# A change to a kernel

A Trainium2 kernel in Tile for eight cores. Each change is traced through the code before it is run; then its result is given, and at the end why.

## The inputs

From the reference program:

~~~python
D_MODEL = 1024
BATCH = 1
SEQ = 1024
DEPTH = 1
N_META = 16
D_MIX = D_MODEL
D_SC = D_MIX // 2
D_CF = D_MIX - D_SC
N_GROUPS_SC = 8
N_GROUPS_CF = 8
SC_WIDTH = 3
CF_WIDTH = 31
D_IN = 3 * D_SC + 2 * D_CF
PEER_HEADS = 8
PEER_N_KEYS = 128
PEER_N_EXPERTS = PEER_N_KEYS * PEER_N_KEYS
PEER_D_KEY = 256
PEER_D_HALF = PEER_D_KEY // 2
PEER_TOPK = 16
PEER_CHUNK = 256
EPS = 1e-6
kernel_name = "hymba_conv_peer_block"
_drawn_inputs = setup_float32
def setup_float32(seed: int = 0) -> dict:
    key = jax.random.key(0)
    ks = jax.random.split(key, 20)
    f32 = jnp.float32
    nrm = lambda k, shape, s: (jax.random.normal(k, shape, f32) * s)
    gain = lambda k, shape: 1.0 + 0.02 * jax.random.normal(k, shape, f32)
    return {
        "x": nrm(ks[0], (BATCH, SEQ, D_MODEL), 1.0),
        "meta_tokens": nrm(ks[1], (N_META, D_MODEL), 1.0),
        "norm_mix_g": gain(ks[2], (DEPTH, D_MODEL)),
        "w_in": nrm(ks[3], (DEPTH, D_MODEL, D_IN), D_MODEL ** -0.5),
        "sc_conv_w": nrm(ks[4], (DEPTH, SC_WIDTH, D_SC), SC_WIDTH ** -0.5),
        "cf_conv_w": nrm(ks[5], (DEPTH, CF_WIDTH, D_CF), CF_WIDTH ** -0.5),
        "cf_conv_b": nrm(ks[6], (DEPTH, D_CF), 0.02),
        "cf_ln_g": gain(ks[7], (DEPTH, D_CF)),
        "cf_ln_b": nrm(ks[8], (DEPTH, D_CF), 0.02),
        "out_norm_g_sc": gain(ks[9], (DEPTH, D_SC)),
        "out_norm_g_cf": gain(ks[10], (DEPTH, D_CF)),
        "w_out": nrm(ks[11], (DEPTH, D_MIX, D_MODEL), D_MIX ** -0.5),
        "norm_ffn_g": gain(ks[12], (DEPTH, D_MODEL)),
        "peer_w_q": nrm(ks[13], (DEPTH, D_MODEL, PEER_HEADS * PEER_D_KEY), D_MODEL ** -0.5),
        "peer_sub_keys": nrm(ks[14], (DEPTH, PEER_HEADS, 2, PEER_N_KEYS, PEER_D_HALF), PEER_D_HALF ** -0.5),
        "peer_u": nrm(ks[15], (DEPTH, PEER_N_EXPERTS, D_MODEL), D_MODEL ** -0.5),
        "peer_v": nrm(ks[16], (DEPTH, PEER_N_EXPERTS, D_MODEL), PEER_HEADS ** -0.5),
        "final_norm_g": gain(ks[17], (D_MODEL,)),
    }
def setup_float32(seed=0):
    import zlib
    import numpy as np
    out = dict(_drawn_inputs(seed))
    spreads = {}
    factors = {'cf_ln_g': 8.695,
     'cf_ln_b': 9.595,
     'out_norm_g_sc': 10.845,
     'out_norm_g_cf': 9.925,
     'norm_ffn_g': 10.172,
     'final_norm_g': 8.335}
    for name, (base, spread) in spreads.items():
        noise = np.random.default_rng([zlib.crc32(name.encode()), seed]).standard_normal(out[name].shape)
        drawn = base * np.exp(spread * noise) if base else spread * noise
        out[name] = __import__('jax').numpy.asarray(drawn.astype(out[name].dtype))
    for name, factor in factors.items():
        out[name] = (out[name] * factor).astype(out[name].dtype)
    return out
def setup_inputs():
    return {k: jnp.asarray(v).astype(jnp.bfloat16) for k, v in setup_float32(0).items()}
~~~

## The kernel

This version passes the check below. Lines that stand in the diff are not repeated here, as marked.

~~~python
from concourse import mybir
import concourse.bass as bass
from concourse.masks import make_identity
from concourse.kernels.custom_comms import mesh
BF = mybir.dt.bfloat16
F32 = mybir.dt.float32
U32 = mybir.dt.uint32
Alu = mybir.AluOpType
Act = mybir.ActivationFunctionType
AX = mybir.AxisListType
CORES = ("core_a", "core_b", "hbm")
G8 = [list(range(8))]
KB = 1024
EPS = 1e-6
NCH = 4
TC = 32
NCAND = 112
def input_shard_spec():
    return {"peer_u": (None, CORES, None), "peer_v": (None, CORES, None)}
def kernel(tc, ins, outs):
# ... lines 21 to 27 stand in the diff
        tc.sbuf_pool(name="big", bufs=1) as big,
        tc.psum_pool(name="psum", bufs=1) as pp,
    ):
        def S(shape, dt, name, bufs=1):
            return sm.tile(shape, dt, name=name, bufs=bufs)
        def B(shape, dt, name, kb):
            return big.tile(shape, dt, name=name, offset=int(kb * KB))
        def MM(name="mm"):
            return pp.tile([128, 512], F32, name=name, tag="mm", bufs=4)
        def TP(name="tp"):
            return pp.tile([128, 8, 128], BF, name=name, tag="tp", bufs=2)
        def CV(name="cv"):
            return pp.tile([128, 512], F32, name=name, tag="cv", bufs=2)
        xo = S([128, 1024], BF, "xo")
        nc.sync.dma_start(out=xo[:], in_=ins["x"][0, bass.ds(pid * 128, 128), :])
        ha = B([32, 1024], BF, "ha", 122)
        hb = B([32, 1024], BF, "hb", 124)
        nc.vector.memset(ha[:], 0.0)
        nc.vector.memset(hb[:], 0.0)
        nc.sync.dma_start(out=ha[:], in_=ins["x"][0, bass.ds((pid * 128 + 992) % 1024, 32), :],
# ... lines 48 to 62 stand in the diff
            nc.sync.dma_start(out=Win[g0][:], in_=ins["w_in"][0, :, g0:g0 + 512].rearrange("(k p) c -> p k c", p=128))
            if i == 1:
                cb = B([1, 512], BF, "cb", 127.5)
                nc.sync.dma_start(out=cb[:], in_=ins["cf_conv_b"][:, :])
                lng = B([128, 512], BF, "lng", 130)
# ... lines 68 to 82 stand in the diff
        mhalf = S([128, 1], F32, "mhalf")
# ... lines 84 to 89 stand in the diff
            nc.vector.tensor_scalar(out=t[p0:p1, :], in0=ms, scalar1=scale, scalar2=eps, op0=Alu.mult, op1=Alu.add)
            nc.gpsimd.tensor_tensor(out=r[p0:p1, :], in0=t[p0:p1, :], in1=mhalf[p0:p1, :], op=Alu.pow)
            return r
        junk = B([128, 1024], F32, "junk", 146)
        ssx = S([128, 1], F32, "ssx")
        nc.scalar.activation(out=junk[:], in_=xo[:], func=Act.Square, accum_out=ssx[:])
        halo = B([32, 1024], BF, "halo", 132)
        nc.vector.tensor_tensor(out=halo[:], in0=ha[:], in1=hb[:], op=Alu.add)
        ssh = S([128, 1], F32, "ssh")
        junk2 = B([32, 1024], F32, "junk2", 142)
        nc.scalar.activation(out=junk2[:], in_=halo[:], func=Act.Square, accum_out=ssh[0:32, :])
# ... lines 101 to 111 stand in the diff
        hn = B([32, 1024], BF, "hn", 136)
        nc.vector.tensor_scalar(out=xn[:], in0=xo[:], scalar1=rx[:], scalar2=None, op0=Alu.mult)
        rh = rstd_of(ssh[0:32, :], 0, 32, "rh", 1.0 / 1024, EPS)
        nc.vector.tensor_scalar(out=hn[:], in0=halo[:], scalar1=rh[0:32, :], scalar2=None, op0=Alu.mult)
        hnT = B([128, 8, 160], BF, "hnT", 138)
        t1 = TP()
        for k in range(8):
            nc.tensor.transpose(t1[:, k, :], xn[:, k * 128:(k + 1) * 128], ident[:])
        nc.vector.tensor_tensor(out=hnT[:, :, 32:160], in0=t1[:],
                                in1=vT[:, 0:8].unsqueeze(2).broadcast_to([128, 8, 128]), op=Alu.mult)
        t2 = TP()
        for k in range(8):
            nc.tensor.transpose(t2[:, k, 0:32], hn[:, k * 128:(k + 1) * 128], ident[0:32, 0:32])
        nc.vector.tensor_tensor(out=hnT[:, :, 0:32], in0=t2[:, :, 0:32],
                                in1=vT[:, 0:8].unsqueeze(2).broadcast_to([128, 8, 32]), op=Alu.mult)
        diag = B([128, 136, 128], BF, "diag", 40)
        dcf = diag[:, 0:124, :].rearrange("p (j c) n -> p j c n", c=4)
        wcf = wT[:, 0:124].rearrange("p (j c) -> p j c", c=4)
        def pool_taps(o, w, n):
# ... lines 131 to 150 stand in the diff
            for k in range(8):
# ... lines 152 to 158 stand in the diff
            pg.append(proj(2048, (2 * half, 2 * half + 1)))
            th.append(B([128, 320], F32, f"th{half}", 146 + 2 * half))
            nc.scalar.activation(out=th[half][:], in_=pg[half][:, 0:320], func=Act.Tanh, scale=0.5)
            act_taps(1 + half)
        act_taps(3)
        dve_taps(0)
        dve_taps(1)
        for half in range(2):
            pa = proj(1536, (2 * half, 2 * half + 1))
# ... lines 168 to 173 stand in the diff
            for j in range(31):
                nc.tensor.matmul(pcf[:, ct * 128:(ct + 1) * 128], lhsT=ucf[:, ct, 2 + j:130 + j], rhs=diag[:, j * 4 + ct, :],
                                 start=False, stop=j == 30)
        bst = S([128, 6], F32, "bst")
        bag = S([128, 2], F32, "bag")
        nc.vector.bn_stats(out=bst[:], in_=pcf[:])
        nc.vector.bn_aggr(out=bag[:], in_=bst[:])
        rln = rstd_of(bag[:, 1:2], 0, 128, "rln", 1.0, EPS)
        z = B([128, 512], F32, "z", 162)
        nc.vector.tensor_scalar(out=z[:], in0=pcf[:], scalar1=bag[:, 0:1], scalar2=rln[:], op0=Alu.subtract, op1=Alu.mult)
        nc.vector.tensor_tensor(out=z[:], in0=z[:], in1=lng[:], op=Alu.mult)
        nc.vector.tensor_tensor(out=z[:], in0=z[:], in1=lnb[:], op=Alu.add)
# ... lines 186 to 200 stand in the diff
        yn = B([128, 1024], BF, "yn", 160)
        nc.scalar.activation(out=tz[:], in_=z[:], func=Act.Square, accum_out=scf[:])
        rcf = rstd_of(scf[:], 0, 128, "rcf", 1.0 / 512, 4 * EPS)
        nc.vector.tensor_scalar(out=yn[:, 512:1024], in0=z[:], scalar1=rcf[:], scalar2=None, op0=Alu.mult)
        pbg = MM("pbg")
        for k in range(8):
            nc.tensor.matmul(pbg[:], lhsT=hnT[:, k, 32:160], rhs=Win[512][:, k, :], start=k == 0, stop=k == 7)
        bgs = B([128, 512], F32, "bgs", 156)
        nc.scalar.copy(out=bgs[:], in_=pbg[:])
# ... lines 210 to 216 stand in the diff
        ssc = S([128, 1], F32, "ssc")
        nc.scalar.activation(out=bgs[:], in_=ysc[:], func=Act.Square, accum_out=ssc[:])
        yT = B([128, 8, 128], BF, "yT", 166)
        def y_T(hf):
            t3 = TP()
            for k in range(4):
                nc.tensor.transpose(t3[:, k, :], yn[:, (4 * hf + k) * 128:(4 * hf + k + 1) * 128], ident[:])
            nc.vector.tensor_tensor(out=yT[:, 4 * hf:4 * hf + 4, :], in0=t3[:, 0:4, :],
                                    in1=vT[:, 8 + 4 * hf:12 + 4 * hf].unsqueeze(2).broadcast_to([128, 4, 128]), op=Alu.mult)
# ... lines 226 to 237 stand in the diff
            for hf in range(2):
                nc.tensor.matmul(ph[hf][:], lhsT=yT[:, k, :], rhs=Wout[:, k, hf * 512:(hf + 1) * 512], start=k == 4, stop=False)
        y_T(0)
        ss2 = S([128, 2], F32, "ss2")
        junk3 = B([128, 1024], F32, "junk3", 146)
        for hf in range(2):
            for k in range(4):
                nc.tensor.matmul(ph[hf][:], lhsT=yT[:, k, :], rhs=Wout[:, k, hf * 512:(hf + 1) * 512], start=False, stop=k == 3)
            nc.vector.tensor_tensor(out=h[:, hf * 512:(hf + 1) * 512], in0=xo[:, hf * 512:(hf + 1) * 512], in1=ph[hf][:], op=Alu.add)
            nc.scalar.activation(out=junk3[:, hf * 512:(hf + 1) * 512], in_=h[:, hf * 512:(hf + 1) * 512], func=Act.Square,
                                 accum_out=ss2[:, hf:hf + 1])
        ss2s = S([128, 1], F32, "ss2s")
        nc.vector.tensor_tensor(out=ss2s[:], in0=ss2[:, 0:1], in1=ss2[:, 1:2], op=Alu.add)
        r2 = rstd_of(ss2s[:], 0, 128, "r2", 1.0 / 1024, EPS)
# ... lines 252 to 270 stand in the diff
            Wq.append(B([128, 8, 512], BF, f"Wq{g}", 8 * g))
# ... lines 272 to 286 stand in the diff
            nc.vector.tensor_copy(out=sel[:, u, u * 16:u * 16 + 16], in_=ident[:, 0:16])
# ... lines 288 to 308 stand in the diff
                f = g * 4 + i
                for k in range(8):
                    nc.tensor.matmul(pq[:, i * 128:(i + 1) * 128], lhsT=Wq[g][:, k, i * 128:(i + 1) * 128], rhs=h2T[:, k, :],
# ... lines 312 to 323 stand in the diff
                sr = S([128, 128], F32, "sr", bufs=2)
                nc.vector.max(out=v[:, hh, sd, 0:8], in_=s[:, f, :])
                nc.vector.match_replace(out=sr[:], in_to_replace=v[:, hh, sd, 0:8], in_values=s[:, f, :], imm_value=-3.0e38)
# ... lines 327 to 335 stand in the diff
                                in1=v[:, :, 1, :].unsqueeze(2).broadcast_to([128, 8, 4, 16]), op=Alu.add)
        nc.vector.tensor_tensor(out=cand[:, :, 64:112].rearrange("p h (i j) -> p h i j", j=4),
                                in0=v[:, :, 0, 4:16].unsqueeze(3).broadcast_to([128, 8, 12, 4]),
                                in1=v[:, :, 1, 0:4].unsqueeze(2).broadcast_to([128, 8, 12, 4]), op=Alu.add)
        vals = S([128, 8, 16], F32, "vals")
        pos = S([128, 8, 16], U32, "pos")
        for hh in range(8):
            cr = S([128, NCAND], F32, "cr", bufs=2)
            nc.vector.max(out=vals[:, hh, 0:8], in_=cand[:, hh, :])
            nc.vector.match_replace(out=cr[:], in_to_replace=vals[:, hh, 0:8], in_values=cand[:, hh, :], imm_value=-3.0e38)
            nc.vector.max(out=vals[:, hh, 8:16], in_=cr[:])
            nc.vector.max_index(out=pos[:, hh, 0:8], in_max=vals[:, hh, 0:8], in_values=cand[:, hh, :])
            nc.vector.max_index(out=pos[:, hh, 8:16], in_max=vals[:, hh, 8:16], in_values=cr[:])
        ex = S([128, 8, 16], F32, "ex")
        nc.vector.tensor_tensor(out=ex[:], in0=vals[:], in1=vals[:, :, 0:1].broadcast_to([128, 8, 16]), op=Alu.subtract)
        nc.scalar.activation(out=ex[:], in_=ex[:], func=Act.Exp)
        zs = S([128, 8], F32, "zs")
        nc.vector.tensor_reduce(out=zs[:], in_=ex[:], axis=AX.X, op=Alu.add)
        nc.vector.reciprocal(out=zs[:], in_=zs[:])
        gat = S([128, 3, 128], BF, "gat")
        nc.vector.tensor_tensor(out=gat[:, 2, :].rearrange("p (a b) -> p a b", b=16), in0=ex[:],
                                in1=zs[:].unsqueeze(2).broadcast_to([128, 8, 16]), op=Alu.mult)
        posf = pos[:].rearrange("p a b -> p (a b)")
        ri = B([128, 4, 128], U32, "ri", 12)
        rf = B([128, 4, 128], F32, "rf", 14)
        ge = S([128, 128], F32, "ge")
        nc.vector.tensor_scalar(out=ri[:, 0, :], in0=posf, scalar1=4, scalar2=None, op0=Alu.logical_shift_right)
        nc.vector.tensor_scalar(out=ri[:, 1, :], in0=posf, scalar1=15, scalar2=None, op0=Alu.bitwise_and)
        nc.vector.tensor_scalar(out=ri[:, 2, :], in0=posf, scalar1=2, scalar2=None, op0=Alu.logical_shift_right)
        nc.vector.tensor_scalar(out=ri[:, 3, :], in0=posf, scalar1=3, scalar2=None, op0=Alu.bitwise_and)
        nc.vector.tensor_scalar(out=ge[:], in0=posf, scalar1=64.0, scalar2=None, op0=Alu.is_ge)
        nc.vector.tensor_copy(out=rf[:], in_=ri[:])
        nc.vector.scalar_tensor_tensor(out=rf[:, 2, :], in0=rf[:, 2, :], scalar=-12.0, in1=rf[:, 0, :], op0=Alu.add, op1=Alu.subtract)
        nc.vector.tensor_tensor(out=rf[:, 3, :], in0=rf[:, 3, :], in1=rf[:, 1, :], op=Alu.subtract)
        nc.vector.tensor_tensor(out=rf[:, 2:4, :], in0=rf[:, 2:4, :], in1=ge[:].unsqueeze(1).broadcast_to([128, 2, 128]), op=Alu.mult)
        rk = S([128, 2, 128], BF, "rk")
        nc.vector.tensor_tensor(out=rk[:], in0=rf[:, 0:2, :], in1=rf[:, 2:4, :], op=Alu.add)
        idf = S([128, 8, 2, 16], BF, "idf")
        nc.vector.tensor_copy(out=idf[:], in_=idx[:])
        for sd in range(2):
            m1 = B([128, 8, 16, 16], BF, f"m1_{sd}", 4 + 4 * sd)
            nc.vector.tensor_tensor(out=m1[:], in0=io16[:].unsqueeze(1).broadcast_to([128, 8, 16, 16]),
                                    in1=rk[:, sd, :].rearrange("p (h k) -> p h k", k=16).unsqueeze(2).broadcast_to([128, 8, 16, 16]),
                                    op=Alu.is_equal)
            nc.vector.tensor_tensor(out=m1[:], in0=m1[:], in1=idf[:, :, sd, :].unsqueeze(3).broadcast_to([128, 8, 16, 16]), op=Alu.mult)
            n = 8
            while n > 1:
# ... lines 383 to 402 stand in the diff
                nc.vector.tensor_tensor(out=Bm[:], in0=ioE[:], in1=gT[:, 1, tk:tk + 16].unsqueeze(1).broadcast_to([128, 128, 16]), op=Alu.is_equal)
                nc.vector.tensor_tensor(out=Am[:], in0=ioE[:], in1=gT[:, 0, tk:tk + 16].unsqueeze(1).broadcast_to([128, 128, 16]), op=Alu.is_equal)
                nc.vector.tensor_tensor(out=Am[:], in0=Am[:], in1=gT[:, 2, tk:tk + 16].unsqueeze(1).broadcast_to([128, 128, 16]), op=Alu.mult)
                for t in range(0, 16, 4):
                    pG = CV("pG")
                    for u in range(4):
                        nc.tensor.matmul(pG[:, u * 128:(u + 1) * 128], lhsT=Bm[:, :, t + u], rhs=Am[:, :, t + u], start=True, stop=True)
                    tt = q * 16 + t
                    nc.scalar.copy(out=send[:, :, :, tt:tt + 4].rearrange("p s e t -> p t (s e)"),
                                   in_=pG[:].rearrange("p (t e) -> p t e", t=4))
            recv = B([128, 8, 16, TC], BF, f"recv{c}", offs[c])
# ... lines 414 to 420 stand in the diff
            for u in range(2):
# ... lines 422 to 428 stand in the diff
            po = [MM("po0"), MM("po1")]
            for b in range(16):
                for hf in range(2):
                    nc.tensor.matmul(po[hf][:], lhsT=Hs[c][:, b, u, :], rhs=V[b // 4][:, b % 4, hf * 512:(hf + 1) * 512],
# ... lines 433 to 467 stand in the diff
            down(c, 1)
# ... lines 469 to 472 stand in the diff
~~~

## The check

Each version is built for the chip and then run in the instruction-level simulator with its race detector on. The run must end, and the outputs must be finite and agree with the reference within bounds. A version can fail by a data race, a semaphore race, a deadlock, NaN or inf, wrong values, a read of memory that it has not written, or a refusal by the build. The simulator fills memory that was never written with NaN and refuses most reads of bytes that still belong to an earlier tile. Tile gives a tile its slot at its first write; tiles of one tag take their slots in the order in which the code first writes them, while other ready work may be reordered; a deadlock over slots is found when the kernel is built. The race detector takes semaphore waits and drains, with what follows from them, as order. Queue order serves between TensorE's matmuls and transposes, except in the row-tile case below; on another engine it does not order a compute instruction's write after an earlier compute instruction's read, whatever the distance. It also counts as data races, when nothing orders them, two engines on one PSUM bank and 32-partition quadrant, reads included; two matmuls from different row tiles of one tiling mode into one bank and quadrant; and two Pool instructions in which different Q7 cores both read or both write the same 16 partitions, the cores being counted from each operand's start partition. A wait on an engine's compute instruction covers its earlier compute instructions. Most reads of SBUF or PSUM bytes last written under another tensor's name are refused, padding included.

## Change 1, to the kernel above

~~~diff
--- before.py
+++ after.py
@@ -21,7 +21,8 @@
     nc = tc.nc
     out = outs[0]
     pid = nc.sync.partition_id()
-    order = {mybir.EngineType.PE, mybir.EngineType.Activation, mybir.EngineType.DVE, mybir.EngineType.SP}
+    order = {mybir.EngineType.PE, mybir.EngineType.Activation, mybir.EngineType.DVE, mybir.EngineType.SP,
+             mybir.EngineType.Pool}
     with (
         tc.manual_schedule(engines=order),
         tc.sbuf_pool(name="small", bufs=1) as sm,
@@ -48,15 +49,13 @@
                           cond=pid > 0, bounds_check="skip_entire_dma")
         nc.sync.dma_start(out=hb[16:32, :], in_=ins["meta_tokens"][:, :],
                           cond=pid < 1, bounds_check="skip_entire_dma")
-        vecs = B([24, 128], BF, "vecs", 126)
-        nc.scalar.dma_start(out=vecs[0:8, :], in_=ins["norm_mix_g"][0].rearrange("(a b) -> a b", b=128))
+        vec1 = B([8, 128], BF, "vec1", 126)
+        nc.scalar.dma_start(out=vec1[:], in_=ins["norm_mix_g"][0].rearrange("(a b) -> a b", b=128))
         cfw = B([124, 128], BF, "cfw", 126.5)
         nc.scalar.dma_start(out=cfw[:], in_=ins["cf_conv_w"][0].rearrange("k (a b) -> (k a) b", b=128))
         scw = B([12, 128], BF, "scw", 127)
         nc.scalar.dma_start(out=scw[:], in_=ins["sc_conv_w"][0].rearrange("k (a b) -> (k a) b", b=128))
-        nc.scalar.dma_start(out=vecs[8:12, :], in_=ins["out_norm_g_sc"][0].rearrange("(a b) -> a b", b=128))
-        nc.scalar.dma_start(out=vecs[12:16, :], in_=ins["out_norm_g_cf"][0].rearrange("(a b) -> a b", b=128))
-        nc.scalar.dma_start(out=vecs[16:24, :], in_=ins["norm_ffn_g"][0].rearrange("(a b) -> a b", b=128))
+        vec2 = B([16, 128], BF, "vec2", 126.25)
         Win = {}
         for i, g0 in enumerate((2048, 1536, 1024, 0, 512)):
             Win[g0] = B([128, 8, 512], BF, f"Win{i}", 8 * i)
@@ -68,15 +67,16 @@
                 lnb = B([128, 512], BF, "lnb", 131)
                 nc.sync.dma_start(out=lng[:], in_=ins["cf_ln_g"][0:1, :].broadcast_to([128, 512]))
                 nc.sync.dma_start(out=lnb[:], in_=ins["cf_ln_b"][0:1, :].broadcast_to([128, 512]))
+                nc.sync.dma_start(out=vec2[0:4, :], in_=ins["out_norm_g_sc"][0].rearrange("(a b) -> a b", b=128))
+                nc.sync.dma_start(out=vec2[4:8, :], in_=ins["out_norm_g_cf"][0].rearrange("(a b) -> a b", b=128))
+                nc.sync.dma_start(out=vec2[8:16, :], in_=ins["norm_ffn_g"][0].rearrange("(a b) -> a b", b=128))
         Wout = B([128, 8, 1024], BF, "Wout", 74)
         nc.sync.dma_start(out=Wout[:, 4:8], in_=ins["w_out"][0, 512:1024, :].rearrange("(k p) c -> p k c", p=128))
         nc.sync.dma_start(out=Wout[:, 0:4], in_=ins["w_out"][0, 0:512, :].rearrange("(k p) c -> p k c", p=128))
-        knat = B([128, 16, 128], BF, "knat", 122)
-        nc.sync.dma_start(out=knat[:], in_=ins["peer_sub_keys"][0].rearrange("h s n d -> n (h s) d"))
         UT = B([128, 16, 8, 128], BF, "UT", 90)
         un = []
         for blk in range(16):
-            un.append(B([128, 1024], BF, f"un{blk}", 170 + 2 * (blk % 4)))
+            un.append(B([128, 1024], BF, f"un{blk}", 2 * blk))
             nc.sync.dma_start(out=un[blk][:], in_=ins["peer_u"][0, blk * 128:(blk + 1) * 128, :])
         ident = S([128, 128], BF, "ident")
         make_identity(nc, ident[:])
@@ -84,6 +84,10 @@
         nc.gpsimd.memset(mhalf[:], -0.5)
         ones1 = S([1, 128], BF, "ones1")
         nc.gpsimd.memset(ones1[:], 1.0)
+        io16 = S([128, 16, 16], BF, "io16")
+        nc.gpsimd.iota(io16[:], pattern=[[1, 16], [0, 16]], base=0, channel_multiplier=0, allow_small_or_imprecise_dtypes=True)
+        ioE = S([128, 128, 16], BF, "ioE")
+        nc.gpsimd.iota(ioE[:], pattern=[[1, 128], [0, 16]], base=0, channel_multiplier=0, allow_small_or_imprecise_dtypes=True)
         def rstd_of(ms, p0, p1, name, scale, eps):
             t = S([128, 1], F32, name + "m")
             r = S([128, 1], F32, name + "r")
@@ -101,11 +105,11 @@
         vT = S([128, 24], F32, "vT")
         wT = S([128, 136], F32, "wT")
         t0 = TP()
-        nc.tensor.transpose(t0[:, 0, 0:24], vecs[:], ident[0:24, 0:24])
+        nc.tensor.transpose(t0[:, 0, 0:8], vec1[:], ident[0:8, 0:8])
         nc.tensor.transpose(t0[:, 1, 0:124], cfw[:], ident[0:124, 0:124])
         nc.tensor.transpose(t0[:, 2, 0:12], scw[:], ident[0:12, 0:12])
         rx = rstd_of(ssx[:], 0, 128, "rx", 1.0 / 1024, EPS)
-        nc.vector.tensor_copy(out=vT[:], in_=t0[:, 0, 0:24])
+        nc.vector.tensor_copy(out=vT[:, 0:8], in_=t0[:, 0, 0:8])
         nc.scalar.mul(out=wT[:, 0:124], in_=t0[:, 1, 0:124], mul=0.5)
         nc.scalar.copy(out=wT[:, 124:136], in_=t0[:, 2, 0:12])
         xn = B([128, 1024], BF, "xn", 134)
@@ -131,20 +135,21 @@
             nc.gpsimd.affine_select(out=o, in_=w.unsqueeze(2).broadcast_to([128, n, 128]), pattern=[[0, n], [1, 128]],
                                     compare_op=Alu.is_equal, fill=0.0, base=0, channel_multiplier=-1)
         for ct in range(4):
-            pool_taps(dcf[:, 0:13, ct, :], wcf[:, 0:13, ct], 13)
+            pool_taps(dcf[:, 0:14, ct, :], wcf[:, 0:14, ct], 14)
         pool_taps(diag[:, 124:136, :], wT[:, 124:136], 12)
         def dve_taps(ct):
-            for j in range(13, 22):
+            for j in range(14, 27):
                 nc.vector.tensor_scalar(out=dcf[:, j, ct, :], in0=ident[:], scalar1=wcf[:, j, ct:ct + 1], scalar2=None, op0=Alu.mult)
         def act_taps(ct):
-            for j in range(22, 31):
+            for j in range(27, 31):
                 nc.scalar.mul(out=dcf[:, j, ct, :], in_=ident[:], mul=wcf[:, j, ct:ct + 1])
-        def proj(col, cts):
+        def proj(col, cts, t0=0):
+            n = 160 - t0
             ps = MM("pj")
             for i, ct in enumerate(cts):
                 for k in range(8):
-                    nc.tensor.matmul(ps[:, i * 160:(i + 1) * 160], lhsT=Win[col][:, k, ct * 128: ct * 128 + 128],
-                                     rhs=hnT[:, k, :], start=k == 0, stop=k == 7)
+                    nc.tensor.matmul(ps[:, i * n:(i + 1) * n], lhsT=Win[col][:, k, ct * 128: ct * 128 + 128],
+                                     rhs=hnT[:, k, t0:], start=k == 0, stop=k == 7)
             return ps
         def load_T(blk, eng):
             t7 = TP()
@@ -152,7 +157,7 @@
                 nc.tensor.transpose(t7[:, k, :], un[blk][:, k * 128:(k + 1) * 128], ident[:])
             (nc.scalar.copy if eng == "a" else nc.vector.tensor_copy)(out=UT[:, blk], in_=t7[:])
         ucf = B([128, 4, 160], BF, "ucf", 141)
-        usc = B([128, 4, 160], BF, "usc", 143)
+        usc = B([128, 4, 130], BF, "usc", 143)
         pg, th = [], []
         act_taps(0)
         for half in range(2):
@@ -168,6 +173,9 @@
             nc.vector.scalar_tensor_tensor(out=ucf[:, 2 * half:2 * half + 2, :].rearrange("p a b -> p (a b)"), in0=th[half][:],
                                            scalar=1.0, in1=pa[:, 0:320], op0=Alu.add, op1=Alu.mult)
             dve_taps(2 + half)
+        t0b = TP()
+        nc.tensor.transpose(t0b[:, 0, 0:16], vec2[:], ident[0:16, 0:16])
+        nc.scalar.copy(out=vT[:, 8:24], in_=t0b[:, 0, 0:16])
         pcf = CV("pcf")
         for ct in range(4):
             nc.tensor.matmul(pcf[:, ct * 128:(ct + 1) * 128], lhsT=ones1[:], rhs=cb[:, ct * 128:(ct + 1) * 128], start=True, stop=False)
@@ -186,15 +194,15 @@
         cgs = []
         for half in range(2):
             cts = (2 * half, 2 * half + 1)
-            pc = proj(1024, cts)
-            cgs.append(B([128, 320], F32, f"cgs{half}", 150 + 2 * half))
-            nc.scalar.copy(out=cgs[half][:], in_=pc[:, 0:320])
-            px = proj(0, cts)
+            pc = proj(1024, cts, 30)
+            cgs.append(B([128, 260], F32, f"cgs{half}", 150 + 2 * half))
+            nc.scalar.copy(out=cgs[half][:], in_=pc[:, 0:260])
+            px = proj(0, cts, 30)
             if half == 0:
                 tz = B([128, 512], F32, "tz", 164)
                 nc.scalar.activation(out=tz[:], in_=z[:], func=Act.Tanh, scale=0.5)
             nc.vector.tensor_tensor(out=usc[:, 2 * half:2 * half + 2, :].rearrange("p a b -> p (a b)"), in0=cgs[half][:],
-                                    in1=px[:, 0:320], op=Alu.mult)
+                                    in1=px[:, 0:260], op=Alu.mult)
             if half == 0:
                 nc.vector.scalar_tensor_tensor(out=z[:], in0=tz[:], scalar=1.0, in1=z[:], op0=Alu.add, op1=Alu.mult)
                 scf = S([128, 1], F32, "scf")
@@ -210,7 +218,7 @@
         psc = CV("psc")
         for ct in range(4):
             for j in range(3):
-                nc.tensor.matmul(psc[:, ct * 128:(ct + 1) * 128], lhsT=usc[:, ct, 30 + j:158 + j],
+                nc.tensor.matmul(psc[:, ct * 128:(ct + 1) * 128], lhsT=usc[:, ct, j:128 + j],
                                  rhs=diag[:, 124 + j * 4 + ct, :], start=j == 0, stop=j == 2)
         ysc = B([128, 512], F32, "ysc", 158)
         nc.vector.tensor_tensor(out=ysc[:], in0=bgs[:], in1=psc[:], op=Alu.mult)
@@ -226,12 +234,6 @@
         y_T(1)
         rsc = rstd_of(ssc[:], 0, 128, "rsc", 1.0 / 512, EPS)
         nc.vector.tensor_scalar(out=yn[:, 0:512], in0=ysc[:], scalar1=rsc[:], scalar2=None, op0=Alu.mult)
-        keysT = B([128, 16, 128], BF, "keysT", 126)
-        for g in range(2):
-            t5 = TP()
-            for f in range(8):
-                nc.tensor.transpose(t5[:, f, :], knat[:, g * 8 + f, :], ident[:])
-            nc.scalar.copy(out=keysT[:, g * 8:g * 8 + 8, :], in_=t5[:])
         h = S([128, 1024], F32, "h")
         ph = [MM("ph0"), MM("ph1")]
         for k in range(4, 8):
@@ -252,19 +254,20 @@
         h2 = B([128, 1024], BF, "h2", 168)
         nc.scalar.mul(out=h2[:, 512:1024], in_=h[:, 512:1024], mul=r2[:])
         nc.vector.tensor_scalar(out=h2[:, 0:512], in0=h[:, 0:512], scalar1=r2[:], scalar2=None, op0=Alu.mult)
-        load_T(0, "a")
-        load_T(1, "a")
+        for blk in range(7):
+            load_T(blk, "a" if blk < 3 else "av"[blk % 2])
         h2T = S([128, 8, 128], BF, "h2T")
         t4 = TP()
         for k in range(8):
             nc.tensor.transpose(t4[:, k, :], h2[:, k * 128:(k + 1) * 128], ident[:])
-        nc.vector.tensor_tensor(out=h2T[:], in0=t4[:], in1=vT[:, 16:24].unsqueeze(2).broadcast_to([128, 8, 128]), op=Alu.mult)
-        hall = B([128, 8, 1024], BF, "hall", 154)
-        with tc.manual_schedule(engines={mybir.EngineType.Pool}):
-            mesh.tile_mesh_allgather_device(tc, hall[:], h2T[:].rearrange("p a b -> p (a b)"), "R p f -> S p R f",
-                                            replica_groups=G8)
-            token = S([1, 1], F32, "token")
-            gate = nc.gpsimd.memset(token[:], 0.0)
+        nc.vector.tensor_tensor(out=h2T[:, 0:6], in0=t4[:, 0:6], in1=vT[:, 16:22].unsqueeze(2).broadcast_to([128, 6, 128]), op=Alu.mult)
+        for k in range(6, 8):
+            nc.scalar.mul(out=h2T[:, k, :], in_=t4[:, k, :], mul=vT[:, 16 + k:17 + k])
+        hall = B([128, 8, 1024], BF, "hall", 40)
+        mesh.tile_mesh_allgather_device(tc, hall[:], h2T[:].rearrange("p a b -> p (a b)"), "R p f -> S p R f",
+                                        replica_groups=G8)
+        token = S([1, 1], F32, "token")
+        gate = nc.gpsimd.memset(token[:], 0.0)
         Wq = []
         V = [None] * 4
         for g in range(4):
@@ -272,15 +275,13 @@
             d = nc.sync.dma_start(out=Wq[g][:], in_=ins["peer_w_q"][0, :, g * 512:(g + 1) * 512].rearrange("(k p) c -> p k c", p=128))
             if g == 0:
                 tc.add_manual_dep(d.ins, gate.ins.name, mybir.DependencyInfo(mybir.DependencyClass.Sync, mybir.DependencyReason.DATA))
+                knat = B([128, 16, 128], BF, "knat", 122)
+                nc.sync.dma_start(out=knat[:], in_=ins["peer_sub_keys"][0].rearrange("h s n d -> n (h s) d"))
         for g in (1, 2, 3, 0):
             V[g] = B([128, 4, 1024], BF, f"V{g}", 122 + 8 * g)
             nc.sync.dma_start(out=V[g][:], in_=ins["peer_v"][0, g * 512:(g + 1) * 512, :].rearrange("(b p) d -> p b d", p=128))
         gfin = S([128, 1024], BF, "gfin")
         nc.sync.dma_start(out=gfin[:], in_=ins["final_norm_g"][:].unsqueeze(0).broadcast_to([128, 1024]))
-        io16 = S([128, 16, 16], BF, "io16")
-        nc.gpsimd.iota(io16[:], pattern=[[1, 16], [0, 16]], base=0, channel_multiplier=0, allow_small_or_imprecise_dtypes=True)
-        ioE = S([128, 128, 16], BF, "ioE")
-        nc.gpsimd.iota(ioE[:], pattern=[[1, 128], [0, 16]], base=0, channel_multiplier=0, allow_small_or_imprecise_dtypes=True)
         sel = S([128, 2, 32], BF, "sel")
         for u in range(2):
             nc.vector.memset(sel[:, u, :], 0.0)
@@ -288,21 +289,28 @@
             for r in range(1, 8):
                 nc.vector.tensor_tensor(out=sel[:, u, u * 16:u * 16 + 16], in0=sel[:, u, u * 16:u * 16 + 16],
                                         in1=ident[:, r * 16:r * 16 + 16], op=Alu.add)
-        for blk in range(2, 16):
+        for blk in range(7, 16):
             load_T(blk, "av"[blk % 2])
-        act = B([128, 16, 8, 128], BF, "act", 40)
+        acts = [B([128, 8, 8, 128], BF, "act0", 56), B([128, 8, 8, 128], BF, "act1", 154)]
         def up(blk, hf):
             pu = MM("pu")
             for k in range(8):
                 nc.tensor.matmul(pu[:], lhsT=UT[:, blk, k, :], rhs=hall[:, 4 * hf:4 * hf + 4, k * 128:(k + 1) * 128],
                                  start=k == 0, stop=k == 7)
-            nc.scalar.activation(out=act[:, blk, 4 * hf:4 * hf + 4, :].rearrange("p a b -> p (a b)"), in_=pu[:],
+            nc.scalar.activation(out=acts[blk // 8][:, blk % 8, 4 * hf:4 * hf + 4, :].rearrange("p a b -> p (a b)"), in_=pu[:],
                                  func=Act.Gelu_apprx_tanh)
         s = B([128, 16, 128], F32, "s", 32)
         v = S([128, 8, 2, 16], F32, "v")
         idx = S([128, 8, 2, 16], U32, "idx")
         up(0, 0)
         up(0, 1)
+        keysT = B([128, 16, 128], BF, "keysT", 126)
+        for g in range(2):
+            t5 = TP()
+            for f in range(8):
+                nc.tensor.transpose(t5[:, f, :], knat[:, g * 8 + f, :], ident[:])
+            nc.scalar.copy(out=keysT[:, g * 8:g * 8 + 8, :], in_=t5[:])
+        nxt = [(b, hf) for b in range(1, 16) for hf in range(2)]
         for g in range(4):
             pq = MM("pq")
             for i in range(4):
@@ -312,12 +320,11 @@
                                      start=k == 0, stop=k == 7)
             qT = S([128, 4, 128], BF, "qT", bufs=2)
             nc.scalar.copy(out=qT[:].rearrange("p a b -> p (a b)"), in_=pq[:])
-            up(1 + g, 0)
+            up(*nxt.pop(0))
             pS = CV("pS")
             for i in range(4):
                 nc.tensor.matmul(pS[:, i * 128:(i + 1) * 128], lhsT=qT[:, i, :], rhs=keysT[:, g * 4 + i, :], start=True, stop=True)
             nc.scalar.copy(out=s[:, g * 4:g * 4 + 4, :].rearrange("p a b -> p (a b)"), in_=pS[:])
-            up(1 + g, 1)
             for i in range(4):
                 f = g * 4 + i
                 hh, sd = f // 2, f % 2
@@ -327,9 +334,8 @@
                 nc.vector.max(out=v[:, hh, sd, 8:16], in_=sr[:])
                 nc.vector.max_index(out=idx[:, hh, sd, 0:8], in_max=v[:, hh, sd, 0:8], in_values=s[:, f, :])
                 nc.vector.max_index(out=idx[:, hh, sd, 8:16], in_max=v[:, hh, sd, 8:16], in_values=sr[:])
-        for blk in range(5, 9):
-            up(blk, 0)
-            up(blk, 1)
+        for _ in range(8):
+            up(*nxt.pop(0))
         cand = B([128, 8, NCAND], F32, "cand", 0)
         nc.vector.tensor_tensor(out=cand[:, :, 0:64].rearrange("p h (i j) -> p h i j", j=16),
                                 in0=v[:, :, 0, 0:4].unsqueeze(3).broadcast_to([128, 8, 4, 16]),
@@ -383,20 +389,21 @@
                 nc.vector.tensor_tensor(out=m1[:, :, 0:n, :], in0=m1[:, :, 0:n, :], in1=m1[:, :, n:2 * n, :], op=Alu.add)
                 n //= 2
             nc.vector.tensor_tensor(out=gat[:, sd, :].rearrange("p (h k) -> p h k", k=16), in0=m1[:, :, 0, :], in1=m1[:, :, 1, :], op=Alu.add)
-        for blk in range(9, 12):
-            up(blk, 0)
-            up(blk, 1)
+        while len(nxt) > 10:
+            up(*nxt.pop(0))
         gT = S([128, 3, 128], BF, "gT")
         t6 = TP()
         for i in range(3):
             nc.tensor.transpose(t6[:, i, :], gat[:, i, :], ident[:])
         nc.vector.tensor_copy(out=gT[:], in_=t6[:, 0:3, :])
         recvs = []
-        offs = [74, 82, 32, 24]
+        offs = [74, 82, 32, 0]
         for c in range(NCH):
-            send = B([128, 8, 16, TC], BF, f"send{c}", 16)
+            send = B([128, 8, 16, TC], BF, f"send{c}", 16 + 8 * (c % 2))
             for q in range(2):
-                up(12 + c, q)
+                up(*nxt.pop(0))
+                if (c, q) in ((0, 1), (2, 0)):
+                    up(*nxt.pop(0))
                 tk = c * TC + q * 16
                 Bm = B([128, 128, 16], BF, f"Bm{c}{q}", 0 + 4 * q)
                 Am = B([128, 128, 16], BF, f"Am{c}{q}", 8 + 4 * q)
@@ -414,7 +421,7 @@
             mesh.tile_mesh_alltoall_device(tc, recv[:].rearrange("p s e t -> p s (e t)"), send[:].rearrange("p s e t -> p s (e t)"),
                                            replica_groups=G8)
             recvs.append(recv)
-        og = B([128, 8, 1024], BF, "og", 154)
+        og = B([128, 8, 1024], BF, "og", 40)
         Hs, s2s, r2s = {}, {}, {}
         def mix(c):
             H = Hs[c] = B([128, 16, 2, 128], BF, f"H{c}", 90 + 8 * (c % 2))
@@ -422,7 +429,7 @@
                 for b in range(0, 16, 8):
                     t_ = c * TC + u * 16
                     nc.vector.tensor_tensor(out=H[:, b:b + 8, u, :].rearrange("p e (r t) -> p e r t", t=16),
-                                            in0=act[:, b:b + 8, :, t_:t_ + 16],
+                                            in0=acts[b // 8][:, :, :, t_:t_ + 16],
                                             in1=recvs[c][:, :, b:b + 8, u * 16:u * 16 + 16].rearrange("p r e t -> p e r t"), op=Alu.mult)
             s2s[c] = B([128, 2, 1024], BF, f"s2_{c}", 114 + 4 * (c % 2))
         def down(c, u):
@@ -433,35 +440,41 @@
                                      start=b == 0, stop=b == 15)
             for hf in range(2):
                 nc.scalar.copy(out=s2s[c][:, u, hf * 512:(hf + 1) * 512], in_=po[hf][:])
-        def reduce(c):
-            r2c = r2s[c] = B([128, 2, 1024], BF, f"r2_{c}", 106 + 4 * (c % 2))
-            mesh.tile_mesh_alltoall_device(tc, r2c[:].rearrange("p a b -> p (a b)"), s2s[c][:].rearrange("p a b -> p (a b)"),
+        def reduce(c, us=(0, 1)):
+            if us[0] == 0:
+                r2s[c] = B([128, 2, 1024], BF, f"r2_{c}", 106 + 4 * (c % 2))
+            r2c = r2s[c][:, us[0]:us[-1] + 1, :].rearrange("p a b -> p (a b)")
+            mesh.tile_mesh_alltoall_device(tc, r2c, s2s[c][:, us[0]:us[-1] + 1, :].rearrange("p a b -> p (a b)"),
                                            "R (S i) f -> S (R i) f", {"i": 16}, replica_groups=G8)
-        def finish(c):
+        def finish(c, us=(0, 1)):
             r2c = r2s[c]
             p0, p1 = c * TC, (c + 1) * TC
-            ssf = S([128, 2], F32, f"ssf{c}")
-            hfin = B([128, 1024], F32, f"hfin{c}", 170)
-            jk = B([128, 512], F32, f"jk{c}", 174)
+            q0, q1 = p0 + 16 * us[0], p0 + 16 * us[-1] + 16
+            n = f"{c}{us[0]}"
+            ssf = S([128, 2], F32, "ssf" + n)
+            hfin = B([128, 1024], F32, "hfin" + n, 170)
+            jk = B([128, 512], F32, "jk" + n, 174)
             for hf in range(2):
                 pr = pp.tile([128, 512], F32, name="pr", tag="tp", bufs=2)
-                for u in range(2):
-                    nc.tensor.matmul(pr[p0:p1, :], lhsT=sel[:, u, :], rhs=r2c[:, u, hf * 512:(hf + 1) * 512], start=u == 0, stop=u == 1)
+                for u in us:
+                    nc.tensor.matmul(pr[p0:p1, :], lhsT=sel[:, u, :], rhs=r2c[:, u, hf * 512:(hf + 1) * 512],
+                                     start=u == us[0], stop=u == us[-1])
                 nc.vector.tensor_tensor(out=hfin[p0:p1, hf * 512:(hf + 1) * 512], in0=h[p0:p1, hf * 512:(hf + 1) * 512],
                                         in1=pr[p0:p1, :], op=Alu.add)
                 nc.scalar.activation(out=jk[p0:p1, :], in_=hfin[p0:p1, hf * 512:(hf + 1) * 512], func=Act.Square,
                                      accum_out=ssf[p0:p1, hf:hf + 1])
-            sst = S([128, 1], F32, f"sst{c}")
+            sst = S([128, 1], F32, "sst" + n)
             nc.vector.tensor_tensor(out=sst[p0:p1, :], in0=ssf[p0:p1, 0:1], in1=ssf[p0:p1, 1:2], op=Alu.add)
-            rf_ = rstd_of(sst[p0:p1, :], p0, p1, f"rfin{c}", 1.0 / 1024, EPS)
-            fo = B([128, 1024], BF, f"fo{c}", 176)
+            rf_ = rstd_of(sst[p0:p1, :], p0, p1, "rfin" + n, 1.0 / 1024, EPS)
+            fo = B([128, 1024], BF, "fo" + n, 176 + 2 * us[0])
             nc.vector.scalar_tensor_tensor(out=fo[p0:p1, :], in0=hfin[p0:p1, :], scalar=rf_[p0:p1, :], in1=gfin[p0:p1, :],
                                            op0=Alu.mult, op1=Alu.mult)
-            mesh.tile_mesh_allgather_device(tc, og[p0:p1], fo[p0:p1, :], "R p f -> S p R f", replica_groups=G8)
-            nc.sync.dma_start(out=out[0].rearrange("(r t) d -> t r d", t=128)[p0:p1], in_=og[p0:p1])
+            mesh.tile_mesh_allgather_device(tc, og[q0:q1], fo[q0:q1, :], "R p f -> S p R f", replica_groups=G8)
+            nc.sync.dma_start(out=out[0].rearrange("(r t) d -> t r d", t=128)[q0:q1], in_=og[q0:q1])
         mix(0)
         mix(1)
-        for c in range(NCH):
+        last = NCH - 1
+        for c in range(last):
             down(c, 0)
             if c > 0:
                 finish(c - 1)
@@ -469,4 +482,10 @@
             reduce(c)
             if c + 2 < NCH:
                 mix(c + 2)
-        finish(NCH - 1)
+        down(last, 0)
+        finish(last - 1)
+        reduce(last, (0,))
+        down(last, 1)
+        reduce(last, (1,))
+        finish(last, (0,))
+        finish(last, (1,))
~~~

### Trace

1. Hunks in the diff's order.
- Pool joins the manually ordered engines.
- `vecs` splits into `vec1` (126) and `vec2` (126.25); `vec2` loads on SP inside the Win loop.
- `knat` moves later; `un{blk}` moves from 170..178 to `2 * blk`, 0..32 KB.
- `io16` and `ioE` iotas move early on Pool.
- `vT` is filled in two parts, the second through a new `t0b` of tag "tp".
- The taps split 14/13/4 between Pool, DVE and ACT.
- `proj` gains a token start; `usc` and `cgs` shrink to 130 and 260 columns.
- `keysT` moves after `up(0, 1)`.
- Seven `load_T` calls come early; the `h2T` product is shared by DVE and ACT; `hall` goes to 40; the nested schedule goes.
- `act` splits into `acts` at 56 and 154; the `up` calls come from the list `nxt`.
- `send` alternates 16/24; `recv3` goes to 0; `og` goes to 40.
- `reduce` and `finish` take `us`; the last chunk is done in two halves.

2. Pool order. Behind `make_identity`, code order on Pool is: memsets, iotas, two pow calls, `affine_select`, four more pow calls, allgather, `token`, four alltoalls, then the pow, allgather and alltoall calls of the tail. Can Pool wait on something that stands behind it on another ordered engine? Each pow waits for a DVE `tensor_scalar` written just above it; `pool_taps` waits for `wT`, written by ACT above it. The tail on every core is `finish(c-1)`, then `reduce(c)`, with the same sequence on all eight. No backward edge from printed lines. The mesh body is not printed.

3. `un` over `Win`. `un0..3` covers 0..8 (Win 2048), `un4..7` covers 8..16 (1536), `un8..11` covers 16..24 (1024), `un12..15` covers 24..32 (0); Win 512 at 32..40 is untouched. The loads stand in code before the projections that read `Win`, so SP stalls at `un0`, `un4`, `un8` and `un12` until the projections that read the `Win` tile under each are through. Do those projections need anything behind `un0` on SP? They do not: Win, `cb`, `lng`, `lnb`, `vec2` and `Wout` are all issued before `un0`. No cycle. All Win reads at 0..32 precede `load_T(0)` on PE.

4. SP afterwards: `Wq[0]` (0..8) waits `gate` and the reads of `un0..3`; then `knat`; then `Wq[1]` waits for `load_T(7)`, `Wq[2]` and `Wq[3]` for blocks 8..15. Is any of those reads behind a Wq on PE? `load_T(7..15)` precedes the `pq` matmuls and needs only `un`, already issued. V[0] at 122..130 waits for `knat` and `keysT`, last read by the fourth `pS`; that needs Wq[3], issued earlier. Closed.

5. `vec1` is 256 bytes at 126..126.25, `vec2` 126.25..126.5, `cfw` from 126.5: disjoint. `vec2` rows 0:4, 4:8 and 8:16 are all written. `t0b[:, 0, 0:16]` goes to `vT[:, 8:24]`, so columns 8..11 are sc, 12..15 cf, 16..23 ffn, as `y_T` and `h2T` index them. The `t0` transposes have K of 8, 124 and 12, all from partition 0; 8, 124 and 12 are even counts, which suits the two-slot writes of a 2-byte transpose in the Trainium skill's PSUM page.

6. Taps: Pool 0..13, DVE 14..26, ACT 27..30 for each of four `ct`: 31 in all, with no gap before the `pcf` loop reads them.

7. `proj(…, 30)`: n = 130, `hnT[:, k, 30:]` is 130 tokens, output columns 0..130 and 130..260. The second group's start clears bits of a finished first group, which no longer accumulates. The old window `30 + j:158 + j` becomes `j:128 + j`; j = 2 ends at 130, the width of `usc`. Same tokens. The parameter `t0` shadows the tile only inside `proj`.

8. `h2T`: DVE reads `t4[:, 0:6]`, ACT reads `t4[:, 6]` and `t4[:, 7]`, one PSUM bank. Is this a bank race? Tile orders two engines on one bank of one tensor. The blocks 0..5 use vT 16..21, ACT uses 22 and 23. Covered, and the allgather reads all eight.

9. Regions. `hall` 40..56 and `act0` 56..72 lie over `diag` 40..74, whose last read is `psc`, long before. `act1` 154..170 lies over `z`, `yn`, `yT` and `h2`, first written at `up(8, …)` after they end; V3 stops at 154. `og` 40..56 follows `hall`, last read by `up(15, 1)`, before the tail. `send` 16..24 and 24..32 lie over dead Wq. `recv3` 0..8 lies over `Bm30` and `Bm31`, whose matmuls precede the call; `Am` is 8..16. `recv2` at 32 follows `s`. The exchange with peers rests on the mesh's own handshake, which is not shown.

10. `nxt` has 15 × 2 = 30 entries. Four pops in the `g` loop leave 26, eight leave 18, the while stops at 10. The chunk loop pops 8 plus extras at (0, 1) and (2, 0): zero left, no pop from an empty list. `acts[blk // 8][:, blk % 8]` and `acts[b // 8]` for b of 0 and 8 match: each block is written once and read whole by `mix`.

11. Tail. The loop runs c = 0, 1, 2: finish(0), finish(1), reduce(0..2), mix(2), mix(3). Then `down(3, 0)`, `finish(2)`, two half reduces with `down(3, 1)` between them, two half finishes. `r2_3` is made when `us[0] == 0`; each half moves [128, 1024] with the same `(S i)` split, i = 16. In `finish(3, (0,))` the matmul with `sel[:, 0, :]` writes rows 96..127: 16 real sums, and zeros where `sel[:, 0, 16:32]` is zero. So are rows 112..127 unwritten? No, they are zero, and `hfin` stays finite. Only 96:112 is gathered. The `(1,)` half is correct in 112:128. Starts of 112 appear only in DMA operands; compute starts at 96.

12. `hfin30` and `hfin31` share 170..174, and `jk` shares 174..176; the second pair takes its slot after release. `fo31` sits at 178..180, disjoint from `fo30`. The two pow calls start at partition 96 alike, so the same Q7 cores touch the same partitions of `mhalf`; the pow calls from partition 0 are ordered ahead through data.

13. Space: `big` now ends at 180 KB = 184320 bytes (178 KB before). `small`, padded to 32 bytes: `xo` 2048, `ident` 256, `ones1` 256, `io16` 512, `ioE` 4096, `vT` 96, `wT` 544, `h` 4096, `h2T` 2048, `gfin` 2048, `sel` 128, `v` and `idx` 2048, `qT` 2048, `sr` 1024, `vals` and `pos` 1024, `cr` 896, `ex` 512, `gat` 768, `ge`, `rk` and `idf` 1536, `gT` 768: 26752. The tiny tiles: 22 from `rstd_of`, 5 `ssf`, 5 `sst`, and `mhalf`, `ssx`, `ssh`, `bst`, `bag`, `scf`, `ssc`, `ss2`, `ss2s`, `token`, `zs`: 43 × 32 = 1376. Total 28128 + 184320 = 212448 against about 212,800, the about 208 KiB usable in the Trainium skill's SBUF page. It fits by about 400 bytes, unless the mesh calls take SBUF of their own.

14. PSUM is unchanged: mm 4, tp 2, cv 2 are eight banks; `t0b` and `pr` reuse "tp".

15. Weighing. No certain fault was found. The tightest point is space, about 400 bytes free. The riskiest new access is the load of `un` into live `Win`, closed by the release of `Win` after PE reads that need nothing behind `un0` on SP. Doubt remains over the unseen mesh body under a fixed Pool order and with split calls. The forecast is a pass.

Verdict before the run: it passes the check (chance of passing: 82 in 100).

### Result

The version deadlocked.

~~~text
concourse.bass_interp.DeadlockException: Deadlock detected!
Tile keysT_946 (needed by I-956, InstTensorCopy from kernel.py::312) is waiting for a slot of tag 'offset=129024 bytes=4096 bufs=1 align_bytes=32' of pool 'big' (bufs=1); live tiles on the bytes of that tag's free slots: V0_808.
If tiles on the same bytes must be live at the same time, give one of them other bytes, for example with offset= or a larger ring window.
Core 0, ins I-966, InstTensorCopy from kernel.py::312 deadlocked waiting for instruction I-956, InstTensorCopy from kernel.py::312 to start in instruction I-966
Core 0, ins I-1001, InstTensorCopy from kernel.py::322 deadlocked waiting for instruction I-966, InstTensorCopy from kernel.py::312 to start in instruction I-1001
Core 0, ins I-1011, InstActivation from kernel.py::300 deadlocked waiting for instruction I-1001, InstTensorCopy from kernel.py::322 to start in instruction I-1011
Core 0, ins I-1013, InstMatmult from kernel.py::326 deadlocked waiting for instruction I-956, InstTensorCopy from kernel.py::312 to complete in instruction I-1013
Core 0, ins I-1013, InstMatmult from kernel.py::326 deadlocked waiting for instruction I-1001, InstTensorCopy from kernel.py::322 to complete in instruction I-1013
Core 0, ins I-1014, InstMatmult from kernel.py::326 deadlocked waiting for instruction I-956, InstTensorCopy from kernel.py::312 to complete in instruction I-1014
Core 0, ins I-1014, InstMatmult from kernel.py::326 deadlocked waiting for instruction I-1001, InstTensorCopy from kernel.py::322 to complete in instruction I-1014
Core 0, ins I-1014, InstMatmult from kernel.py::326 deadlocked waiting for instruction I-1013, InstMatmult from kernel.py::326 to start in instruction I-1014
Core 0, ins I-1015, InstMatmult from kernel.py::326 deadlocked waiting for instruction 
~~~

## Trying a fix

The message says that `keysT` (offset 129024, which is 126 KB, 4096 bytes) waits for live `V0`. `V[0]` covers 122..130 KB, so it holds all of `keysT`. The change moved the first write of `keysT` below `up(0, 1)`, while the load of `V[0]` stayed above it. Overlapping tiles keep their first writes in program order, so `keysT` waits for the last read of `V[0]`, in `down`. Those matmuls stand on PE behind the `pS` matmuls (I-1013), which need `keysT` (I-956). The `qT` copy (I-1001) and the `up` activation (I-1011) queue behind I-966, the second `keysT` copy. Step 4 assumed the opposite order. The load must follow `keysT`'s last read: placed after the `g` loop, it keeps the new place of `keysT`. `V[1]` to `V[3]`, at 130..154, do not overlap it.

~~~diff
--- before.py
+++ after.py
@@ -278,5 +278,5 @@
                 knat = B([128, 16, 128], BF, "knat", 122)
                 nc.sync.dma_start(out=knat[:], in_=ins["peer_sub_keys"][0].rearrange("h s n d -> n (h s) d"))
-        for g in (1, 2, 3, 0):
+        for g in (1, 2, 3):
             V[g] = B([128, 4, 1024], BF, f"V{g}", 122 + 8 * g)
             nc.sync.dma_start(out=V[g][:], in_=ins["peer_v"][0, g * 512:(g + 1) * 512, :].rearrange("(b p) d -> p b d", p=128))
@@ -337,4 +337,6 @@
         for _ in range(8):
             up(*nxt.pop(0))
+        V[0] = B([128, 4, 1024], BF, "V0", 122)
+        nc.sync.dma_start(out=V[0][:], in_=ins["peer_v"][0, 0:512, :].rearrange("(b p) d -> p b d", p=128))
         cand = B([128, 8, NCAND], F32, "cand", 0)
         nc.vector.tensor_tensor(out=cand[:, :, 0:64].rearrange("p h (i j) -> p h i j", j=16),
~~~

`keysT` now gets 126..130 before `V0`, and `V0` waits only for the reads of `knat` and the fourth group of `pS` matmuls, which need nothing behind it on SP. `down` comes much later, and `V[0]` is still filled. Bytes and tile counts stay the same. The other overlaps recounted have their first writes in the order of use. The remaining risk is a fault in the unprinted mesh bodies or in the split tail that this deadlock hid. Chance of passing: 77 in 100.

The patched version passed the check.

The run confirms that writing `V[0]` after the fourth group of `pS` matmuls ends the deadlock, and that no second fault stood behind it for this check; the patched version was not run on a chip. The patch cures the fault for the check and leaves every other part of the change in place. The load must follow the last read of `keysT` in time, but in the code it need only stand below the first write of `keysT`: Tile then makes it wait for those reads.

## Why change 1 failed

For tiles placed by offset on overlapping bytes, Tile keeps the first writes in program order, each waiting for the last use of the tiles written earlier there. An earlier tile does not wait for one whose first write stands later. Before the change, `keysT` was written ahead of the loop that loads `V`, so `V[0]` waited for the `pS` reads of `keysT`, which needed nothing of `V[0]`.

On a chip. The build stops while the instructions are being ordered, so no program exists and nothing reaches a chip.

The trace in hindsight. Step 4 went wrong. It says that V[0] "waits for `knat` and `keysT`, last read by the fourth `pS`" and closes. That takes for granted that `V[0]` waits for a tile whose first write stands later in the code. The diff shows the loop `for g in (1, 2, 3, 0):` above the new place of `keysT`.

Step 9 compared old and new users of several regions but left out 122..130, where the move changed which of the two tiles the code writes first.

The about 400 free bytes of step 13 played no part in this result. Nor did the load of `un` over `Win`, which step 15 calls the riskiest new access: the patched version keeps it and passes.

To carry over. When a change moves a tile's first write past the first write of another tile on overlapping bytes, check which of the two the code now writes first, and whether the one that takes the bytes can be released without the one that waits.
